# A change to a kernel

A Trainium2 kernel in raw Bass. Each change is traced through the code before it is run; then its result is given, and at the end why.

## The inputs

From the reference program:

~~~python
D_MODEL = 1024
BATCH = 1
SEQ = 512
DEPTH = 2
CHUNK = 64
EPS = 1e-6
ATT_HEAD_DIM = 64
ATT_Q_HEADS = 8
ATT_KV_HEADS = 2
ATT_GROUP = ATT_Q_HEADS // ATT_KV_HEADS
WINDOW = 128
SGU_BLOCK = 128
SGU_GROUPS = 8
SGU_GROUP_DIM = 64
SGU_WIDTH = SGU_GROUPS * SGU_GROUP_DIM
Q_W = ATT_Q_HEADS * ATT_HEAD_DIM
KV_W = ATT_KV_HEADS * ATT_HEAD_DIM
IN_W = Q_W + 2 * KV_W + 2 * SGU_WIDTH
MIX_W = Q_W + SGU_WIDTH
D_FF = 4 * D_MODEL
kernel_name = "hybrid_swa_sink_alibi_gmlp_block"
_drawn_inputs = setup_inputs
def setup_inputs(seed: int = 0) -> dict:
    key = jax.random.key(seed)
    ks = jax.random.split(key, 12)
    f32 = jnp.float32
    x = jax.random.normal(ks[0], (BATCH, SEQ, D_MODEL), f32)
    norm_mix = 1.0 + 0.05 * jax.random.normal(ks[1], (DEPTH, D_MODEL), f32)
    w_in = jax.random.normal(ks[2], (DEPTH, D_MODEL, IN_W), f32) * D_MODEL ** -0.5
    sinks = 0.5 * jax.random.normal(ks[3], (DEPTH, ATT_Q_HEADS), f32)
    w_s = jax.random.normal(ks[4], (DEPTH, SGU_GROUPS, SGU_BLOCK, SGU_BLOCK), f32) * SGU_BLOCK ** -0.5
    b_s = 1.0 + 0.1 * jax.random.normal(ks[5], (DEPTH, SGU_GROUPS, SGU_BLOCK), f32)
    w_o = jax.random.normal(ks[6], (DEPTH, MIX_W, D_MODEL), f32) * MIX_W ** -0.5
    norm_ffn = 1.0 + 0.05 * jax.random.normal(ks[7], (DEPTH, D_MODEL), f32)
    w_up = jax.random.normal(ks[8], (DEPTH, D_MODEL, D_FF), f32) * D_MODEL ** -0.5
    w_down = jax.random.normal(ks[9], (DEPTH, D_FF, D_MODEL), f32) * D_FF ** -0.5
    norm_final = 1.0 + 0.05 * jax.random.normal(ks[10], (D_MODEL,), f32)
    return {"x": x, "norm_mix": norm_mix, "w_in": w_in, "sinks": sinks,
            "w_s": w_s, "b_s": b_s, "w_o": w_o, "norm_ffn": norm_ffn,
            "w_up": w_up, "w_down": w_down, "norm_final": norm_final}
def setup_inputs(seed=0):
    import zlib
    import numpy as np
    out = dict(_drawn_inputs(seed))
    spreads = {}
    factors = {'sinks': 6.901}
    for name, (base, spread) in spreads.items():
        noise = np.random.default_rng([zlib.crc32(name.encode()), seed]).standard_normal(out[name].shape)
        drawn = base * np.exp(spread * noise) if base else spread * noise
        out[name] = __import__('jax').numpy.asarray(drawn.astype(out[name].dtype))
    for name, factor in factors.items():
        out[name] = (out[name] * factor).astype(out[name].dtype)
    return out
~~~

## The kernel

This version passes the check below. Parts that the changes do not touch are left out, as marked.

~~~python
from contextlib import ExitStack
import concourse.bass as bass
from concourse import mybir
F32 = mybir.dt.float32
F32R = mybir.dt.float32r
ALU = mybir.AluOpType
ACT = mybir.ActivationFunctionType
AX = mybir.AxisListType
P = 128
DEPTH = 2
SEQ = 512
D = 1024
KC = D // P
CHUNK = 64
NCH = SEQ // CHUNK
HD = 64
HQ = 8
NT = SEQ // P
GROUPS = 8
FF = 4 * D
QUARTERS = FF // D
# ... lines 22 to 25 left out
HALF = SEQ // 2
A12, A11, A22, F1, F7, F2, F5, F6, A21 = range(9)
FACTORS = 7
M3, M4, M2, M1, M6, M5, M7 = range(7)
PRODUCTS = ((A11, 0, ((0, 0, 1), (1, 0, 1))), (A22, 1, ((0, 1, 1), (1, 1, 1))), (F2, 2, ((1, 1, 1), (1, 0, -1))),
            (F1, 0, ((0, 1, 1), (1, 0, 1))), (F6, 1, ((1, 0, 1),)), (F5, 2, ((0, 0, 1), (0, 1, -1))),
            (F7, 0, ((0, 1, 1),)))
READ_BEFORE = {M1: M3, M6: M4, M5: M2, M7: M1}
# ... lines 34 to 87 stand in the diff
    return True
LOWS_BY_DVE = [0]
# ... lines 90 to 128 stand in the diff
            return ctx.enter_context(nc.sbuf_tensor(name, shape, dt))
        def sem(name):
            return ctx.enter_context(nc.semaphore(name))
        whi = sb("whi", [P, SLOTS, D], F32R)
        wlo = sb("wlo", [P, SLOTS, D], F32R)
# ... lines 134 to 156 stand in the diff
        xlo = sb("xlo", [P, KC, SEQ], F32R)
# ... lines 158 to 178 left out
        sspart = sb("sspart", [P, 2])
# ... lines 180 to 186 stand in the diff
        const_landed = sem("const_landed")
# ... lines 188 to 195 left out
        w_used = sem("w_used")
# ... lines 197 to 202 left out
        xlo_ready = sem("xlo_ready")
        tile_done = sem("tile_done")
        x_added = sem("x_added")
# ... lines 206 to 217 left out
        vband_taken = sem("vband_taken")
# ... lines 219 to 226 stand in the diff
        gelu_ready = sem("gelu_ready")
# ... lines 228 to 233 left out
        vn_ready = sem("vn_ready")
# ... lines 235 to 242 stand in the diff
        weights_summed = sem("weights_summed")
# ... lines 244 to 251 left out
        def bank(l, i):
            return banks[i ^ 4 if l % 2 else i]
        def mixbuf(pr):
            return (vt if pr % 2 else kt)[:, CHUNK:]
# ... lines 256 to 258 left out
            return hid[:, 4 * (i % 2):4 * (i % 2) + 4, :].rearrange("p f k -> p (f k)")
# ... lines 260 to 266 stand in the diff
            if low_by_vector(n):
                engine.wait_ge(low_by_dve, LOWS_BY_DVE[n + 1])
            else:
                engine.wait_ge(low_by_pool, n + 1 - LOWS_BY_DVE[n + 1])
        block = ctx.enter_context(nc.Block())
        @block.sync
        def _(sp):
            def load(row, slot):
                sp.dma_start(raw_at(slot), weights[row]).then_inc(raw_landed[slot], 16)
            def load_mix(l, pos):
                if pos >= 4:
                    wait_low(sp, nth(l, pos - 4))
                elif l:
                    wait_low(sp, nth(l - 1, down_pos(QUARTERS - 1, M7 if pos < 2 else M6, pos % 2)))
                load(l * LAYER_ROWS + pos, mix_slot(pos))
            def load_up(l, q, i):
# ... lines 283 to 302 stand in the diff
                if n:
                    sp.wait_ge(xn_ready, n * NT)
                sp.dma_start(gbc[:, :], gains[n:n + 1, :].broadcast_to([P, D])).then_inc(gain_landed, 16)
            def load_gate(l):
                lo, hi = slice(0, CHUNK), slice(CHUNK, P)
# ... lines 308 to 316 left out
            sp.dma_start(bias[:, :, :].rearrange("p c k -> p (c k)"), alibi).then_inc(const_landed, 16)
            for r in range(2):
# ... lines 319 to 330 stand in the diff
                    for r in (M2, M5, M3, M4, M6, M7):
# ... lines 332 to 346 left out
        def _(pool):
            pool.memset(eps[:, 0:1], EPS)
            pool.memset(eps[:, 1:2], 4 * EPS).then_inc(eps_set, 1)
            def low(n):
                pool.wait_ge(whi_ready, n + 1)
# ... lines 352 to 364 stand in the diff
                    for r in (M3, M4, M6, M7):
# ... lines 366 to 368 left out
        def _(pe):
            def three(o, hi, lo, n, wc, tokens, first, last, weights_move):
                s = n % SLOTS
                if weights_move:
                    pe.matmul(o, hi[:, tokens], wlo[:, s, wc], start=first, stop=False)
                    pe.matmul(o, hi[:, tokens], whi[:, s, wc], start=False, stop=False)
                    return pe.matmul(o, lo[:, tokens], whi[:, s, wc], start=False, stop=last)
                pe.matmul(o, wlo[:, s, wc], hi[:, tokens], start=first, stop=False)
                pe.matmul(o, whi[:, s, wc], hi[:, tokens], start=False, stop=False)
                return pe.matmul(o, whi[:, s, wc], lo[:, tokens], start=False, stop=last)
# ... lines 379 to 386 left out
            def turn(norm, i):
                l = norm // 2
                pe.wait_ge(xn_ready, norm * NT + i + 1)
                if i >= 2:
                    pe.wait_ge(xlo_ready, norm * 8 + (i - 2) * 2 + 2)
                for b in range(2):
                    for c in range(4):
                        mm = pe.transpose(turn_bank(l, i, b)[:, tok(c)], xn(i)[:, tok(4 * b + c)], ident[:, :])
                    mm.then_inc(turned, 1)
            def gate_values(l, s4, places):
                n = nth(l, GV_POS + s4)
                wait_low(pe, n)
                for i in places:
# ... lines 400 to 404 left out
                    for b in range(2):
                        mm = three(bank(l, 4 + i)[:, :], xhi[:, 2 * s4 + b, :], xlo[:, 2 * s4 + b, :], n,
                                   slice(b * 512, (b + 1) * 512), tokens, s4 == 0 and b == 0, s4 == 3 and b == 1, True)
                    if i == NT - 1:
# ... lines 409 to 459 stand in the diff
                            product_banks(l, q, r, k)
                        mm = product_step(l, q, r, j, k)
                        if k == 0 and j == PAIRS - 1:
                            mm.then_inc(tile_done, 1)
                    if j % 2:
                        mm.then_inc(w_used, 1)
            def last_products(l, q, after):
                for k in range(2):
# ... lines 468 to 473 stand in the diff
                            if k == 0 and j == PAIRS - 1:
                                mm.then_inc(tile_done, 1)
                            if k == 1 and j % 2:
                                mm.then_inc(w_used, 1)
                        after(2 * k + r - M5)
# ... lines 479 to 524 left out
            def mix_positions(l, pr):
                pe.wait_ge(pt_taken, l * 8 + (pr + 1))
                for t in range(NT):
                    for r in range(2):
                        g = 2 * pr + r
                        mm = pe.matmul(sgu_bank(l, pr)[r * HD:(r + 1) * HD, tok(t)],
                                       gv[:, t, g * HD:(g + 1) * HD], wst[:, g, :], start=True, stop=True)
# ... lines 532 to 538 stand in the diff
                            mm = pe.matmul(bank(l, 4 + b)[part, (n % 2) * 256:(n % 2 + 1) * 256],
                                           vband[:, n, part], band[:, 2 * half:2 * half + 2, n, :],
                                           start=True, stop=True)
# ... lines 542 to 550 stand in the diff
                return columns(bank(l, up_bank(q, i)), nth(l, up_pos(q, i)), xhi, xlo, tokens)
# ... lines 552 to 558 left out
            for l in range(DEPTH):
# ... lines 560 to 601 left out
                def turn_others(kc):
                    if kc == 2:
                        turn_probs(l, 2)
                    if kc == 5:
# ... lines 606 to 621 stand in the diff
                up(l, 0, 2, early)
                for m in range(3):
                    up(l, 0, m, late).then_inc(w_used, 1)
# ... lines 625 to 635 left out
        def _(act):
# ... lines 637 to 646 stand in the diff
                    elif r in (M2, M5):
                        act.wait_ge(raw_landed[slot], 16 * block_loads(l, q, r, g))
# ... lines 649 to 652 left out
                if n >= SLOTS:
                    act.wait_ge(w_used, n - SLOTS + 1)
                act.activation(whi[:, n % SLOTS, :], raw_at(slot), ACT.Copy).then_inc(whi_ready, 1)
            def squares(norm, i):
# ... lines 657 to 668 stand in the diff
                act.activation(rt[:, c:c + 1], ss[:, c:c + 1], ACT.Sqrt, scale=1.0 / D, bias=eps[:, 0:1]) \
                    .then_inc(root_ready, 1)
            def turned_high(norm, i):
                l, t = norm // 2, order(norm)[i]
                for b in range(2):
                    act.wait_ge(turned, norm * 8 + i * 2 + b + 1)
                    act.copy(xhi[:, 4 * b:4 * b + 4, tok(t)],
                             turn_bank(l, i, b)[:, :].rearrange("p (c k) -> p c k", c=4)).then_inc(xhi_ready, 1)
# ... lines 677 to 693 left out
            for l in range(DEPTH):
                def hi(pos):
                    high(nth(l, pos))
# ... lines 697 to 725 left out
                def take_values():
                    for nh in range(2):
                        act.wait_ge(vband_filled, l * 2 + (nh + 1))
                        act.copy(vband[:, 4 * nh:4 * nh + 4, :],
                                 bank(l, 4 + nh)[:, :].rearrange("p (n k) -> p n k", n=4)).then_inc(vband_taken, 1)
                def take_turned(ci):
                    c = C_ORDER[ci]
                    for f in range(2 * ci, 2 * ci + 2):
# ... lines 734 to 746 stand in the diff
                gelu_square(2)
# ... lines 748 to 781 left out
# ... lines 782 to 816 stand in the diff
                    high(first)
# ... lines 818 to 823 left out
                    squares(norm, 3)
# ... lines 825 to 831 stand in the diff
                    act.activation(z[:, i % 2, :], bank(l, up_bank(q, i))[:, :], ACT.Relu).then_inc(relu_ready, 1)
# ... lines 833 to 838 left out
                def a11_high(q, j):
                    act.wait_ge(hid_ready, (l * QUARTERS + q) * KC + 2 * j + 1)
                    act.copy(fhi[:, 0, j, :], hid[:, A11, :]).then_inc(hid_hi, 1)
# ... lines 842 to 876 left out
        def _(dve):
# ... lines 878 to 883 left out
            def normed(norm, i):
                t, c = order(norm)[i], norm * NT + i
                close(norm, i)
                if i >= 2:
                    dve.wait_ge(turned, norm * 8 + (i - 2) * 2 + 2)
                dve.scalar_tensor_tensor(xn(i), xt[:, t, :], rr[:, c:c + 1], gbc[:, :], ALU.mult, ALU.mult) \
                    .then_inc(xn_ready, 1)
            def turned_low(norm, i):
                l, t = norm // 2, order(norm)[i]
                for b in range(2):
                    dve.wait_ge(xhi_ready, norm * 8 + i * 2 + b + 1)
                    dve.tensor_tensor(xlo[:, 4 * b:4 * b + 4, tok(t)],
                                      turn_bank(l, i, b)[:, :].rearrange("p (c k) -> p c k", c=4),
                                      xhi[:, 4 * b:4 * b + 4, tok(t)], ALU.subtract).then_inc(xlo_ready, 1)
            def low(n):
                dve.wait_ge(whi_ready, n + 1)
                dve.tensor_tensor(wlo[:, n % SLOTS, :], raw_at(raw_slot(n)), whi[:, n % SLOTS, :], ALU.subtract) \
                    .then_inc(low_by_dve, 1)
# ... lines 902 to 914 left out
            for l in range(DEPTH):
# ... lines 916 to 987 left out
                def mixed(pr):
                    dve.wait_ge(sgu_filled, l * 4 + (pr + 1))
                    if pr >= 2:
                        dve.wait_ge(sgu_ready, l * 4 + (pr - 1))
                    dve.tensor_tensor(mixbuf(pr).rearrange("p (t i) -> p t i", t=NT),
                                      sgu_bank(l, pr)[:, :].rearrange("p (t i) -> p t i", t=NT),
                                      bsb[:, pr:pr + 1, :].broadcast_to([P, NT, P]), ALU.add).then_inc(sgu_taken, 1)
# ... lines 995 to 1014 stand in the diff
                dve.memset(kt[:, 0:CHUNK], 0.0)
                dve.memset(vt[:, 0:CHUNK], 0.0).then_inc(pads_set, 1)
# ... lines 1017 to 1054 left out
                product(0)
# ... lines 1056 to 1089 stand in the diff
                    dve.tensor_tensor(flo[:, 0, j, :], hid[:, A11, :], fhi[:, 0, j, :], ALU.subtract).then_inc(hid_lo, 1)
                def factors(q, j):
                    dve.wait_ge(hid_ready, (l * QUARTERS + q) * KC + 2 * j + 2)
# ... lines 1093 to 1105 left out
                def low_down(q, r, g):
# ... lines 1107 to 1114 stand in the diff
                        dve.wait_ge(tile_done, tiled_down(l, q, r))
                    else:
                        dve.wait_ge(w_used, nth(l, down_pos(q, r, 1)) + 1)
# ... lines 1118 to 1127 left out
                def add_both(q, r):
# ... lines 1129 to 1133 left out
                    for row, col, sign in PRODUCTS[r][2]:
                        wait_block(q, r, 1, row, col)
                        block = xt[:, 2 * row:2 * row + 2, col * 512:(col + 1) * 512]
# ... lines 1137 to 1142 stand in the diff
                    factors(q, 0)
# ... lines 1144 to 1175 left out
                    if q < QUARTERS - 1:
# ... lines 1177 to 1180 left out
                        low_up(q + 1, 2)
# ... lines 1182 to 1202 stand in the diff
                dve.scalar_tensor_tensor(xt[:, t, :], xt[:, t, :], rr[:, c:c + 1], gbc[:, :], ALU.mult, ALU.mult) \
# ... lines 1204 to 1218 left out
def kernel(**inputs):
# ... lines 1220 to 1223 left out
    L = DEPTH
    qw, kvw, sw = HQ * HD, 2 * HD, GROUPS * HD
# ... lines 1226 to 1229 left out
    at = [qw, qw + kvw, qw + 2 * kvw, qw + 2 * kvw + sw, qw + 2 * kvw + 2 * sw]
    k_cols, v_cols, u_cols, gv_cols = (w_in[:, :, s:e] for s, e in zip(at, at[1:]))
# ... lines 1232 to 1242 stand in the diff
    mlp = np.concatenate([up, down], axis=2).reshape(L, -1, P, D)
    stream = np.concatenate([gv_part, tiles(k_cols), tiles(q_cols), tiles(v_cols), tiles(u_cols), wo, mlp],
                            axis=1).reshape(L * LAYER_ROWS, P, D)
# ... lines 1246 to 1271 left out
~~~

## The check

Each version is built for the chip and then run in the instruction-level simulator with its race detector on. The run must end, and the outputs must be finite and agree with the reference within bounds. A version can fail by a data race, a semaphore race, a deadlock, NaN or inf, wrong values, a read of memory that it has not written, or a refusal by the build. The simulator fills memory that was never written with NaN and refuses most reads of bytes that still belong to an earlier tile.

## Change 1, to the kernel above

~~~diff
--- before.py
+++ after.py
@@ -34,54 +34,69 @@
 PAIRS = KC // 2
 UP_ORDER = (0, 4, 1, 5, 2, 6, 3, 7)
 UP_BANKS = ((2, 3, 0, 1), (1, 3, 0, 2))
-GV_POS, K_POS, Q_POS, V_POS, U_POS, WO_POS, MLP_POS = 0, 4, 5, 9, 10, 14, 22
+GV_POS, K_POS, Q_POS, V_POS, U_POS, WO_POS, MLP_POS = 0, 4, 5, 9, 10, 14, 28
 PER_QUARTER = KC + 2 * len(PRODUCTS)
 PER_LAYER = MLP_POS + QUARTERS * PER_QUARTER
 SLOTS = 5
 WARM = 6
 REWARM = 2
-RAW_SLOTS = 8
+RAW_SLOTS = 10
 B11, B12, B21, B22 = range(4)
 PRODUCT_SLOT = (0, 2, 4, 4, 0, 6, 2)
+WO_SLOT = (0, 2, 0, 0, 8, 2, 0)
 PRODUCT_BLOCKS = ((B11, B21), (B22, B12), (B12,), None, (B11, B12), (B21,), (B22, B21))
-MIX_LOADS = (5, 5, 6, 6, 0, 0, 0, 0)
-QUARTER_LOADS = (4, 4, 4, 4, 1, 1, 1, 1)
+MIX_LOADS = (6, 6, 6, 6, 0, 0, 0, 0, 1, 1)
+QUARTER_LOADS = (4, 4, 4, 4, 1, 1, 1, 1, 0, 0)
+WO_LOADS = {0: 4, 1: 5, 2: 5, 4: 1, 5: 6, 6: 6}
+WO_ADDS = (2, 2, 1, 1, 0, 0, 0, 0, 1, 1)
 QUARTER_ADDS = 2
 QUARTER_ROWS = 2 * KC
-LAYER_ROWS = MLP_POS + QUARTERS * QUARTER_ROWS
-MIX_PAIRS = ((4, 5), (6, 0), (1, 2), (3, 7))
+MLP_ROW = WO_POS + KC
+LAYER_ROWS = MLP_ROW + QUARTERS * QUARTER_ROWS
+WO_PAIRS = (1, 0, 2, 3, 1, 2, 3)
+WO_READ_BEFORE = {M6: M3, M5: M2, M7: M1}
 C_ORDER = (0, 2, 1, 3)
+ATTEND_ORDER = (2, 3, 0, 1)
 NORMS = 2 * DEPTH + 1
 def nth(l, pos):
     return l * PER_LAYER + pos
 def up_pos(q, i):
     return MLP_POS + q * PER_QUARTER + i
 def down_pos(q, r, g):
-    return MLP_POS + q * PER_QUARTER + KC + 2 * r + g
-def wo_pos(h, g):
-    return WO_POS + h * 4 + g
+    return (MLP_POS + q * PER_QUARTER + KC if q >= 0 else WO_POS) + 2 * r + g
+def product_slot(q, r):
+    return PRODUCT_SLOT[r] if q >= 0 else WO_SLOT[r]
 def loads(l, slot):
     return l * (MIX_LOADS[slot] + QUARTERS * QUARTER_LOADS[slot])
 def mix_slot(pos):
     return (pos + 2) % 4
 def block_loads(l, q, r, g):
-    slot = PRODUCT_SLOT[r] + g
+    slot = product_slot(q, r) + g
+    if q < 0:
+        return loads(l, slot) + WO_LOADS[r]
     late = 4 if r in (M6, M7) else 3 if r in (M3, M4) else 1
     return loads(l, slot) + MIX_LOADS[slot] + q * QUARTER_LOADS[slot] + late
 def block_adds(l, q, r):
-    return (l * QUARTERS + q) * QUARTER_ADDS + (2 if r in (M6, M7) else 1)
+    slot = product_slot(q, r)
+    before = l * (WO_ADDS[slot] + (QUARTERS * QUARTER_ADDS if slot < 4 else 0))
+    if q < 0:
+        return before + (2 if r == M7 else 1)
+    return before + WO_ADDS[slot] + q * QUARTER_ADDS + (2 if r in (M6, M7) else 1)
 def up_loads(l, q, i):
     return loads(l, i % 4) + MIX_LOADS[i % 4] + q * QUARTER_LOADS[i % 4] + i // 4 + 1
 def raw_slot(n):
     l, pos = divmod(n, PER_LAYER)
+    if pos < WO_POS:
+        return mix_slot(pos)
     if pos < MLP_POS:
-        return mix_slot(pos)
+        return WO_SLOT[(pos - WO_POS) // 2] + pos % 2
     i = (pos - MLP_POS) % PER_QUARTER
     return i % 4 if i < KC else PRODUCT_SLOT[(i - KC) // 2] + i % 2
+WO_LOW_BY_VECTOR = (down_pos(-1, M2, 1), down_pos(-1, M1, 0), down_pos(-1, M1, 1), down_pos(-1, M5, 0), down_pos(-1, M7, 0))
 def low_by_vector(n):
     l, pos = divmod(n, PER_LAYER)
     if pos < MLP_POS:
-        return n < 2
+        return n < 2 or pos in WO_LOW_BY_VECTOR
     q, i = divmod(pos - MLP_POS, PER_QUARTER)
     if i < KC:
         return q > 0 or i > 4
@@ -90,39 +105,37 @@
 for _n in range(DEPTH * PER_LAYER):
     LOWS_BY_DVE.append(LOWS_BY_DVE[-1] + low_by_vector(_n))
 def block_row(l, q, b, g):
-    return l * LAYER_ROWS + MLP_POS + q * QUARTER_ROWS + KC + 2 * b + g
+    return l * LAYER_ROWS + (MLP_ROW + q * QUARTER_ROWS + KC if q >= 0 else WO_POS) + 2 * b + g
 def summed_weights(l, q, g):
-    return (l * QUARTERS + q) * 2 + g + 1
+    return (l * (QUARTERS + 1) + q + 1) * 2 + g + 1
 def order(norm):
-    return (2, 3, 0, 1) if norm and norm % 2 == 0 else (0, 1, 2, 3)
+    return (2, 3, 0, 1) if norm else (0, 1, 2, 3)
 def adds_of(r):
     return len(PRODUCTS[r][2])
 ADDS_DOWN = 2 * sum(adds_of(r) for r in range(len(PRODUCTS)))
-ADDS = 2 * NT + QUARTERS * ADDS_DOWN
-TILED = 2 * (NT - 1) + QUARTERS * len(PRODUCTS)
-def added(l, h, t):
-    return l * ADDS + h * NT + t + 1
+ADDS = (QUARTERS + 1) * ADDS_DOWN
+TILED = (QUARTERS + 1) * len(PRODUCTS)
+def last_of_stage(q):
+    return q in (-1, QUARTERS - 1)
 def added_down(l, q, r, k):
     i = 2 * sum(adds_of(p) for p in range(r)) + (k + 1) * adds_of(r)
-    if q == QUARTERS - 1 and r == M5:
+    if last_of_stage(q) and r == M5:
         i += k * adds_of(M7)
-    elif q == QUARTERS - 1 and r == M7:
+    elif last_of_stage(q) and r == M7:
         i -= (1 - k) * adds_of(M5)
-    return l * ADDS + 2 * NT + q * ADDS_DOWN + i
+    return l * ADDS + (q + 1) * ADDS_DOWN + i
 def by_tiles(q, r):
-    return q == QUARTERS - 1 and r in (M6, M5, M7)
+    return last_of_stage(q) and r in (M6, M5, M7)
 def added_block(l, q, r, k, i):
     if by_tiles(q, r):
         return added_down(l, q, r, k) - adds_of(r) + i + 1
     return added_down(l, q, r, 1) - 2 * adds_of(r) + 2 * (i + 1)
-def tiled(l, h, t):
-    return l * TILED + h * (NT - 1) + t + 1
 def tiled_down(l, q, r):
-    return l * TILED + 2 * (NT - 1) + q * len(PRODUCTS) + r + 1
+    return l * TILED + (q + 1) * len(PRODUCTS) + r + 1
 def up_bank(q, i):
     return 2 * UP_BANKS[q % 2][i // 2] + i % 2
 def down_bank(q, r, k):
-    return 2 * UP_BANKS[q % 2][PRODUCTS[r][1]] + k
+    return 2 * (UP_BANKS[q % 2][PRODUCTS[r][1]] if q >= 0 else WO_PAIRS[r]) + k
 def build(nc, x, gains, weights, sinks, ws, bs, alibi, ident_in, out):
     with ExitStack() as ctx:
         def sb(name, shape, dt=F32):
@@ -134,23 +147,26 @@
         with ExitStack() as mixer:
             def sbm(name, shape, dt=F32):
                 return mixer.enter_context(nc.sbuf_tensor(name, shape, dt))
-            ahi = sbm("ahi", [P, KC, SEQ], F32R)
-            alo = sbm("alo", [P, KC, SEQ], F32R)
             qt = sbm("qt", [P, NCH, 4, CHUNK])
-            vband = sbm("vband", [P, NCH, P])
-            band = sbm("band", [P, 4, NCH, P])
+            gv = sbm("gv", [P, NT, SEQ])
             ut = sbm("ut", [P, 4, SEQ])
-            gv = sbm("gv", [P, NT, SEQ])
             pp = sbm("pp", [P, 2, SEQ])
             sq = sbm("sq", [P, 2, SEQ])
-            kt = sbm("kt", [P, CHUNK + SEQ])
-            vt = sbm("vt", [P, CHUNK + SEQ])
+            sbm("rest_1", [P, D])
+            band = sbm("band", [P, 4, NCH, P])
+            vband = sbm("vband", [P, NCH, P])
+            mixed_at = sbm("mixed_at", [P, 4, PAIRS, HALF])
+            differ = sbm("differ", [P, 2, PAIRS, HALF])
+            with ExitStack() as gating:
+                kt = gating.enter_context(nc.sbuf_tensor("kt", [P, CHUNK + SEQ], F32))
+                vt = gating.enter_context(nc.sbuf_tensor("vt", [P, CHUNK + SEQ], F32))
+            rawm = sbm("rawm", [P, 2, D])
         fhi = sb("fhi", [P, FACTORS, PAIRS, HALF], F32R)
         flo = sb("flo", [P, FACTORS, PAIRS, HALF], F32R)
         hid = sb("hid", [P, A21 + 1, HALF])
         z = sb("z", [P, 2, SEQ])
-        rawx = sb("rawx", [P, RAW_SLOTS - 4, D])
-        sb("rest", [P, 896])
+        rawx = sb("rawx", [P, 4, D])
+        sb("rest_2", [P, 768])
         raw = sb("raw", [P, 4, D])
         xt = sb("xt", [P, NT, D])
         xhi = sb("xhi", [P, KC, SEQ], F32R)
@@ -180,7 +196,7 @@
         bank_pairs = [ctx.enter_context(nc.psum_tensor(f"bank_pair{i}", [P, 2, 512], F32)) for i in range(4)]
         banks = [bank_pairs[i // 2][:, i % 2, :] for i in range(8)]
         raw_landed = [sem(f"raw_landed{s}") for s in range(RAW_SLOTS)]
-        sum_landed = [sem(f"sum_landed{s}") for s in range(4)]
+        sum_landed = {s: sem(f"sum_landed{s}") for s in (0, 1, 2, 3, 8, 9)}
         x_landed = [sem(f"x_landed{t}") for t in range(NT)]
         gain_landed = sem("gain_landed")
         ident_landed = sem("ident_landed")
@@ -219,8 +235,14 @@
         pt_filled = sem("pt_filled")
         pt_taken = sem("pt_taken")
         pv_filled = sem("pv_filled")
-        att_hi = sem("att_hi")
-        att_lo = sem("att_lo")
+        att_copied = sem("att_copied")
+        a11_hi = sem("a11_hi")
+        a11_lo = sem("a11_lo")
+        a22_hi = sem("a22_hi")
+        a22_lo = sem("a22_lo")
+        differ_ready = sem("differ_ready")
+        differ_hi = sem("differ_hi")
+        differ_lo = sem("differ_lo")
         square_ready = sem("square_ready")
         poly_ready = sem("poly_ready")
         tanh_ready = sem("tanh_ready")
@@ -235,8 +257,6 @@
         sgu_filled = sem("sgu_filled")
         sgu_taken = sem("sgu_taken")
         sgu_ready = sem("sgu_ready")
-        sgu_hi = sem("sgu_hi")
-        sgu_lo = sem("sgu_lo")
         relu_ready = sem("relu_ready")
         hid_ready = sem("hid_ready")
         factors_ready = sem("factors_ready")
@@ -260,7 +280,7 @@
         def turn_bank(l, i, b):
             return bank(l, 2 * (i % 2) + b)
         def raw_at(slot):
-            return raw[:, slot, :] if slot < 4 else rawx[:, slot - 4, :]
+            return raw[:, slot, :] if slot < 4 else rawx[:, slot - 4, :] if slot < 8 else rawm[:, slot - 8, :]
         def tok(t):
             return slice(t * P, (t + 1) * P)
         def wait_low(engine, n):
@@ -283,20 +303,26 @@
                 if i >= 4:
                     wait_low(sp, nth(l, up_pos(q, i - 4)))
                 elif q == 0:
-                    wait_low(sp, nth(l, MLP_POS - 4 + i))
+                    wait_low(sp, nth(l, down_pos(-1, M7 if i < 2 else M5, i % 2)))
                 else:
                     wait_low(sp, nth(l, down_pos(q - 1, M6 if i < 2 else M7, i % 2)))
-                load(l * LAYER_ROWS + MLP_POS + q * QUARTER_ROWS + i, i % 4)
+                load(l * LAYER_ROWS + MLP_ROW + q * QUARTER_ROWS + i, i % 4)
             def load_block(l, q, r, g):
-                if r in (M3, M4):
+                if q < 0 and r in (M3, M4):
+                    wait_low(sp, nth(l, WO_POS - 4 + WO_SLOT[r] + g))
+                elif q < 0 and r == M6:
+                    sp.wait_ge(sgu_ready, l * 4 + 4)
+                elif q < 0:
+                    wait_low(sp, nth(l, down_pos(q, {M2: M3, M5: M4, M7: M1}[r], g)))
+                elif r in (M3, M4):
                     wait_low(sp, nth(l, up_pos(q, 4 + PRODUCT_SLOT[r] + g)))
                 elif r in (M6, M7):
                     wait_low(sp, nth(l, down_pos(q, M3 if r == M6 else M4, g)))
                 elif q == 0:
-                    sp.wait_ge(w_used, nth(l, wo_pos(1, 3)) + 1)
+                    sp.wait_ge(w_used, nth(l, down_pos(-1, M7, 1)) + 1)
                 else:
                     wait_low(sp, nth(l, down_pos(q - 1, M1 if r == M2 else M5, g)))
-                load(block_row(l, q, PRODUCT_BLOCKS[r][0], g), PRODUCT_SLOT[r] + g)
+                load(block_row(l, q, PRODUCT_BLOCKS[r][0], g), product_slot(q, r) + g)
             def load_x(t):
                 sp.dma_start(xt[:, t, :], x[t]).then_inc(x_landed[t], 16)
             def load_gain(n):
@@ -319,12 +345,15 @@
                 src = sinks[:, r].rearrange("(a l) c -> a (l c)", a=1).broadcast_to([HD, DEPTH * 4])
                 sp.dma_start(sink[r * HD:(r + 1) * HD, :], src).then_inc(const_landed, 16)
             for l in range(DEPTH):
-                for pos in range(4 if l == 0 else 0, MLP_POS):
+                for pos in range(4 if l == 0 else 0, WO_POS):
                     load_mix(l, pos)
                     if pos == K_POS:
                         load_gate(l)
                     if pos == U_POS:
                         load_gain(2 * l + 1)
+                for r in (M3, M4, M2, M5, M6, M7):
+                    for g in range(2):
+                        load_block(l, -1, r, g)
                 for q in range(QUARTERS):
                     for i in range(KC):
                         load_up(l, q, i)
@@ -352,13 +381,29 @@
                 pool.tensor_tensor(wlo[:, n % SLOTS, :], raw_at(raw_slot(n)), whi[:, n % SLOTS, :], ALU.subtract) \
                     .then_inc(low_by_pool, 1)
             def add_block(l, q, r, g):
-                slot = PRODUCT_SLOT[r] + g
+                slot = product_slot(q, r) + g
                 pool.wait_ge(raw_landed[slot], 16 * block_loads(l, q, r, g))
                 pool.dma_start(raw_at(slot), weights[block_row(l, q, PRODUCT_BLOCKS[r][1], g)], accum_op=ALU.add) \
                     .then_inc(sum_landed[slot], 16)
             for l in range(DEPTH):
-                for pos in range(2 if l == 0 else 0, MLP_POS):
+                for pos in range(2 if l == 0 else 0, U_POS + 2):
                     low(nth(l, pos))
+                for r in (M3, M4):
+                    for g in range(2):
+                        add_block(l, -1, r, g)
+                    low(nth(l, U_POS + 2 + r - M3))
+                for r in (M3, M4):
+                    for g in range(2):
+                        low(nth(l, down_pos(-1, r, g)))
+                low(nth(l, down_pos(-1, M2, 0)))
+                for r in (M6, M7):
+                    for g in range(2):
+                        add_block(l, -1, r, g)
+                    if r == M6:
+                        for g in range(2):
+                            low(nth(l, down_pos(-1, M6, g)))
+                low(nth(l, down_pos(-1, M5, 1)))
+                low(nth(l, down_pos(-1, M7, 1)))
                 for q in range(QUARTERS):
                     for i in range(5 if q == 0 else 0):
                         low(nth(l, up_pos(q, i)))
@@ -409,51 +454,37 @@
                         mm.then_inc(w_used, 1)
                     elif s4 == 3:
                         mm.then_inc(gv_done, 1)
-            def mixed_half(l, before_chunk):
-                for g in range(4):
-                    n = nth(l, wo_pos(0, g))
-                    wait_low(pe, n)
-                    for t in range(NT):
-                        for b in range(2):
-                            kc = MIX_PAIRS[g][b]
-                            if t == 0:
-                                before_chunk(kc)
-                            mm = three(bank(l, t)[:, :], ahi[:, kc, :], alo[:, kc, :], n,
-                                       slice(b * 512, (b + 1) * 512), tok(t), g == 0 and b == 0, g == 3 and b == 1, True)
-                        if g == 3 and t < NT - 1:
-                            mm.then_inc(tile_done, 1)
-                    mm.then_inc(w_used, 1)
-            def mixed_tiles(l, after_tile):
-                for t in range(NT):
-                    for g in range(4):
-                        n = nth(l, wo_pos(1, g))
-                        if t == 0:
-                            wait_low(pe, n)
-                        for b in range(2):
-                            kc = MIX_PAIRS[g][b]
-                            mm = three(bank(l, 4 + t)[:, :], ahi[:, kc, :], alo[:, kc, :], n,
-                                       slice(b * 512, (b + 1) * 512), tok(t), g == 0 and b == 0, g == 3 and b == 1, True)
-                        if t == NT - 1:
-                            mm.then_inc(w_used, 1)
-                    if t < NT - 1:
-                        mm.then_inc(tile_done, 1)
-                    after_tile(t)
             def product_step(l, q, r, j, k):
                 f = PRODUCTS[r][0]
                 return three(bank(l, down_bank(q, r, k))[:, :], fhi[:, f - A11, j, :], flo[:, f - A11, j, :],
                              nth(l, down_pos(q, r, j // 2)), slice((j % 2) * 512, (j % 2 + 1) * 512), tok(k),
                              j == 0, j == PAIRS - 1, True)
             def product_banks(l, q, r, k):
-                if r in READ_BEFORE:
-                    p = READ_BEFORE[r]
+                if q < 0 and r == M3:
+                    pe.wait_ge(gelu_ready, l * 8 + 6)
+                elif q < 0 and r == M4:
+                    pe.wait_ge(gelu_ready, l * 8 + 8)
+                elif q < 0 and r in (M2, M1):
+                    pe.wait_ge(att_copied, l * 4 + 4)
+                elif r in (READ_BEFORE if q >= 0 else WO_READ_BEFORE):
+                    p = READ_BEFORE[r] if q >= 0 else WO_READ_BEFORE[r]
                     pe.wait_ge(x_added, added_block(l, q, p, k, adds_of(p) - 1))
                 else:
                     pe.wait_ge(relu_ready, (l * QUARTERS + q) * KC + 2 * PRODUCTS[r][1] + k + 1)
+            def mixed_factor(l, r, j):
+                if r == M3 and j in (0, PAIRS - 1):
+                    pe.wait_ge(a11_lo, l * 2 + (2 if j else 1))
+                elif r == M4 and j == 0:
+                    pe.wait_ge(a22_lo, l + 1)
+                elif r > M4 and j == 0:
+                    pe.wait_ge(differ_lo, l * 5 + r - M4)
             def product(l, q, r):
                 for j in range(PAIRS):
                     if j % 2 == 0:
                         wait_low(pe, nth(l, down_pos(q, r, j // 2)))
-                    if r in (M3, M4):
+                    if q < 0:
+                        mixed_factor(l, r, j)
+                    elif r in (M3, M4):
                         pe.wait_ge(hid_lo, ((l * QUARTERS + q) * PAIRS + j) * 2 + (2 if r == M4 else 1))
                     for k in range(2):
                         if j == 0:
@@ -468,6 +499,8 @@
                     for r in (M5, M7):
                         product_banks(l, q, r, k)
                         for j in range(PAIRS):
+                            if k == 0 and q < 0:
+                                mixed_factor(l, r, j)
                             if k == 0 and j % 2 == 0:
                                 wait_low(pe, nth(l, down_pos(q, r, j // 2)))
                             mm = product_step(l, q, r, j, k)
@@ -532,7 +565,7 @@
                 mm.then_inc(sgu_filled, 1)
             def attend(l):
                 pe.wait_ge(pt_taken, l * 8 + 8)
-                for b in range(4):
+                for b in ATTEND_ORDER:
                     for n in range(2 * b, 2 * b + 2):
                         for half in range(2):
                             part = slice(half * HD, (half + 1) * HD)
@@ -542,9 +575,9 @@
                     mm.then_inc(pv_filled, 1)
             def up(l, q, i, tokens=slice(0, SEQ)):
                 if q == 0:
-                    pe.wait_ge(xlo_ready, (2 * l + 1) * 8 + tokens.stop // P * 2)
-                    if tokens.start == 0 and i < 4:
-                        pe.wait_ge(x_added, added(l, 1, i))
+                    pe.wait_ge(xlo_ready, (2 * l + 1) * 8 + (4 if tokens.start else 8))
+                    if tokens.stop == SEQ and i < 4:
+                        pe.wait_ge(x_added, added_down(l, -1, M5 if i < 2 else M7, i % 2))
                 elif i >= 2:
                     p = (M6, M5, M7)[i // 2 - 1]
                     pe.wait_ge(x_added, added_block(l, q - 1, p, i % 2, adds_of(p) - 1))
@@ -606,16 +639,10 @@
                         turn_probs(l, 3)
                 project(l, U_POS + 3, turn_others)
                 attend(l)
-                def mixed(kc):
-                    if kc >= 4:
-                        pe.wait_ge(sgu_lo, l * 4 + (kc - 4 + 1))
-                    else:
-                        pe.wait_ge(att_lo, l * 4 + 4)
-                pe.wait_ge(gelu_ready, l * 8 + 8)
-                mixed_half(l, mixed)
-                pe.wait_ge(att_lo, l * 4 + 4)
-                mixed_tiles(l, lambda t: turn(2 * l + 1, t - 1) if t else None)
-                early, late = slice(0, HALF), slice(HALF, SEQ)
+                for r in (M3, M4, M2, M1, M6):
+                    product(l, -1, r)
+                last_products(l, -1, lambda i: turn(2 * l + 1, i - 1) if i else None)
+                late, early = slice(0, HALF), slice(HALF, SEQ)
                 up(l, 0, 0, early)
                 up(l, 0, 1, early)
                 turn(2 * l + 1, 3)
@@ -637,10 +664,10 @@
             def high(n):
                 l, pos = divmod(n, PER_LAYER)
                 slot = raw_slot(n)
-                if pos < MLP_POS:
+                if pos < WO_POS:
                     act.wait_ge(raw_landed[slot], 16 * (loads(l, slot) + pos // 4 + 1))
                 else:
-                    q, i = divmod(pos - MLP_POS, PER_QUARTER)
+                    q, i = divmod(pos - MLP_POS, PER_QUARTER) if pos >= MLP_POS else (-1, pos - WO_POS + KC)
                     r, g = divmod(i - KC, 2)
                     if i < KC:
                         act.wait_ge(raw_landed[slot], 16 * up_loads(l, q, i))
@@ -657,12 +684,9 @@
                 l, t, c = norm // 2, order(norm)[i], norm * NT + i
                 if norm == 0:
                     act.wait_ge(x_landed[t], 16)
-                elif norm % 2:
-                    act.wait_ge(x_added, added(l, 1, i))
-                elif i < 2:
-                    act.wait_ge(x_added, added_down(l - 1, QUARTERS - 1, M6, i))
                 else:
-                    act.wait_ge(x_added, added_down(l - 1, QUARTERS - 1, M7, i - 2))
+                    at, q = (l, -1) if norm % 2 else (l - 1, QUARTERS - 1)
+                    act.wait_ge(x_added, added_down(at, q, M6, i) if i < 2 else added_down(at, q, M7, i - 2))
                 act.activation(z[:, :, :].rearrange("p a k -> p (a k)"), xt[:, t, :], ACT.Square,
                                accum_out=ss[:, c:c + 1]).then_inc(summed, 1)
                 act.wait_ge(summed, c + 1)
@@ -734,13 +758,21 @@
                         act.wait_ge(pt_filled, l * 8 + (f + 1))
                         act.copy(band[:, c, 4 * (f % 2):4 * (f % 2) + 4, :],
                                  bank(l, 4 + (f + 2) % 4)[:, :].rearrange("p (n k) -> p n k", n=4)).then_inc(pt_taken, 1)
-                def product_high(pr):
-                    act.wait_ge(sgu_ready, l * 4 + (pr + 1))
-                    act.copy(ahi[:, 4 + pr, :], sq[:, pr % 2, :]).then_inc(sgu_hi, 1)
-                def attended_high(b):
-                    act.wait_ge(pv_filled, l * 4 + (b + 1))
-                    act.copy(ahi[:, 0:4, tok(b)].rearrange("p t (n q) -> p t n q", n=2),
-                             bank(l, 4 + b)[:, :].rearrange("p (n t q) -> p t n q", n=2, t=4)).then_inc(att_hi, 1)
+                def a11_high(part):
+                    chunks = slice(0, 3) if part == 0 else slice(3, 4)
+                    act.wait_ge(sgu_ready, l * 4 + chunks.stop)
+                    act.copy(fhi[:, 0, chunks, :], mixed_at[:, 0, chunks, :]).then_inc(a11_hi, 1)
+                def attended(i):
+                    b = ATTEND_ORDER[i]
+                    act.wait_ge(pv_filled, l * 4 + (i + 1))
+                    act.copy(mixed_at[:, 2 + b // 2, :, tok(b % 2)].rearrange("p t (n q) -> p t n q", n=2),
+                             bank(l, 4 + b)[:, :].rearrange("p (n t q) -> p t n q", n=2, t=4)).then_inc(att_copied, 1)
+                def a22_high():
+                    act.wait_ge(att_copied, l * 4 + 2)
+                    act.copy(fhi[:, 1, :, :], mixed_at[:, 3, :, :]).then_inc(a22_hi, 1)
+                def difference_high(r):
+                    act.wait_ge(differ_ready, l * 5 + r - M4)
+                    act.copy(fhi[:, PRODUCTS[r][0] - A11, :, :], differ[:, r % 2, :, :]).then_inc(differ_hi, 1)
                 gelu_square(0)
                 gelu_square(1)
                 tanh(0)
@@ -782,35 +814,33 @@
                 hi(17)
                 gelu_square(6)
                 tanh(6)
-                product_high(0)
-                product_high(1)
                 take_turned(2)
                 take_turned(3)
-                product_high(2)
+                a11_high(0)
                 gelu_square(7)
-                attended_high(0)
+                attended(0)
                 tanh(7)
-                attended_high(1)
-                attended_high(2)
-                attended_high(3)
-                product_high(3)
-                hi(18)
+                attended(1)
+                a22_high()
+                attended(2)
+                attended(3)
+                a11_high(1)
+                hi(down_pos(-1, M2, 0))
                 act.activation(root[:, :], eps[:, 0:1], ACT.Sqrt)
-                for g in range(1, 4):
-                    hi(wo_pos(1, g))
-                def close_mixer(norm, first):
-                    for t in range(NT):
-                        if t:
-                            turned_high(norm, t - 1)
-                        squares(norm, t)
-                        if t == 1:
-                            high(first)
-                        if t == 2:
-                            high(first + 1)
-                            high(first + 2)
-                    high(first + 3)
-                    turned_high(norm, NT - 1)
-                    high(first + 4)
+                difference_high(M2)
+                hi(down_pos(-1, M2, 1))
+                difference_high(M1)
+                hi(down_pos(-1, M1, 0))
+                hi(down_pos(-1, M1, 1))
+                difference_high(M6)
+                hi(down_pos(-1, M6, 0))
+                difference_high(M5)
+                hi(down_pos(-1, M6, 1))
+                difference_high(M7)
+                hi(down_pos(-1, M5, 0))
+                hi(down_pos(-1, M5, 1))
+                hi(down_pos(-1, M7, 0))
+                hi(down_pos(-1, M7, 1))
                 def close_layer(norm, first):
                     squares(norm, 0)
                     squares(norm, 1)
@@ -825,7 +855,7 @@
                     high(first + 3)
                     turned_high(norm, 3)
                     high(first + 4)
-                close_mixer(2 * l + 1, nth(l, up_pos(0, 0)))
+                close_layer(2 * l + 1, nth(l, up_pos(0, 0)))
                 def hidden(q, i):
                     c = (l * QUARTERS + q) * KC + i
                     act.wait_ge(w_used, nth(l, up_pos(q, i)) + 1)
@@ -995,20 +1025,29 @@
                 def product(pr):
                     dve.wait_ge(gelu_ready, l * 8 + (4 + pr + 1))
                     dve.wait_ge(sgu_taken, l * 4 + (pr + 1))
-                    if pr >= 2:
-                        dve.wait_ge(sgu_lo, l * 4 + (pr - 1))
-                    dve.scalar_tensor_tensor(sq[:, pr % 2, :], mixbuf(pr), 0.5, ut[:, pr, :],
+                    by_block = lambda ap: ap.rearrange("p (b t) -> p b t", b=2)
+                    dve.scalar_tensor_tensor(mixed_at[:, 0:2, pr, :], by_block(mixbuf(pr)), 0.5, by_block(ut[:, pr, :]),
                                              ALU.mult, ALU.mult).then_inc(sgu_ready, 1)
-                def sgu_low(pr):
-                    dve.wait_ge(sgu_hi, l * 4 + (pr + 1))
-                    dve.tensor_tensor(alo[:, 4 + pr, :], sq[:, pr % 2, :], ahi[:, 4 + pr, :], ALU.subtract) \
-                        .then_inc(sgu_lo, 1)
-                def attended_low(b):
-                    dve.wait_ge(att_hi, l * 4 + (b + 1))
-                    dve.tensor_tensor(alo[:, 0:4, tok(b)].rearrange("p t (n q) -> p t n q", n=2),
-                                      bank(l, 4 + b)[:, :].rearrange("p (n t q) -> p t n q", n=2, t=4),
-                                      ahi[:, 0:4, tok(b)].rearrange("p t (n q) -> p t n q", n=2),
-                                      ALU.subtract).then_inc(att_lo, 1)
+                def a11_mixed_low(part):
+                    chunks = slice(0, 3) if part == 0 else slice(3, 4)
+                    dve.wait_ge(a11_hi, l * 2 + part + 1)
+                    dve.tensor_tensor(flo[:, 0, chunks, :], mixed_at[:, 0, chunks, :], fhi[:, 0, chunks, :],
+                                      ALU.subtract).then_inc(a11_lo, 1)
+                def a22_mixed_low():
+                    dve.wait_ge(a22_hi, l + 1)
+                    dve.tensor_tensor(flo[:, 1, :, :], mixed_at[:, 3, :, :], fhi[:, 1, :, :], ALU.subtract) \
+                        .then_inc(a22_lo, 1)
+                def difference(r):
+                    a11, a21, a12, a22 = (mixed_at[:, i, :, :] for i in range(4))
+                    one, other = {M2: (a21, a22), M1: (a11, a22), M6: (a21, a11), M5: (a12, a11), M7: (a12, a22)}[r]
+                    dve.wait_ge(att_copied, l * 4 + 4)
+                    dve.wait_ge(sgu_ready, l * 4 + 4)
+                    dve.tensor_tensor(differ[:, r % 2, :, :], one, other, ALU.subtract).then_inc(differ_ready, 1)
+                def difference_low(r):
+                    f = PRODUCTS[r][0] - A11
+                    dve.wait_ge(differ_hi, l * 5 + r - M4)
+                    dve.tensor_tensor(flo[:, f, :, :], differ[:, r % 2, :, :], fhi[:, f, :, :], ALU.subtract) \
+                        .then_inc(differ_lo, 1)
                 def gate_tile(i):
                     gate(i, gv[:, order(2 * l)[i], :])
                 poly(0)
@@ -1056,34 +1095,13 @@
                 product(1)
                 mixed(2)
                 mixed(3)
-                sgu_low(0)
-                sgu_low(1)
                 product(2)
-                sgu_low(2)
+                a11_mixed_low(0)
                 poly(7)
-                attended_low(0)
                 gate(7, ut[:, 3, :])
                 product(3)
-                attended_low(1)
-                attended_low(2)
-                attended_low(3)
-                sgu_low(3)
-                def add(h, t):
-                    if t < NT - 1:
-                        dve.wait_ge(tile_done, tiled(l, h, t))
-                    else:
-                        dve.wait_ge(w_used, nth(l, wo_pos(h, 3)) + 1)
-                    cols = slice(h * 512, (h + 1) * 512)
-                    dve.tensor_tensor(xt[:, t, cols], bank(l, 4 * h + t)[:, :], xt[:, t, cols], ALU.add) \
-                        .then_inc(x_added, 1)
-                for t in range(NT):
-                    add(0, t)
-                for t in range(NT):
-                    add(1, t)
-                    if t:
-                        turned_low(2 * l + 1, t - 1)
-                    normed(2 * l + 1, t)
-                turned_low(2 * l + 1, NT - 1)
+                a11_mixed_low(1)
+                a22_mixed_low()
                 def a11_low(q, j):
                     c = (l * QUARTERS + q) * PAIRS + j
                     dve.wait_ge(hid_hi, 2 * c + 1)
@@ -1107,8 +1125,8 @@
                     low(nth(l, down_pos(q, r, g)))
                 def sum_m1(q, g):
                     wait_low(dve, nth(l, down_pos(q, M2, g)))
-                    dve.wait_ge(raw_landed[PRODUCT_SLOT[M5] + g], 16 * block_loads(l, q, M5, g))
-                    b12, b21 = raw_at(PRODUCT_SLOT[M1] + g), raw_at(PRODUCT_SLOT[M5] + g)
+                    dve.wait_ge(raw_landed[product_slot(q, M5) + g], 16 * block_loads(l, q, M5, g))
+                    b12, b21 = raw_at(product_slot(q, M1) + g), raw_at(product_slot(q, M5) + g)
                     dve.tensor_tensor(b12, b12, b21, ALU.subtract).then_inc(weights_summed, 1)
                 def add_product(q, r, k):
                     if k == 0:
@@ -1137,6 +1155,42 @@
                         pair = bank_pairs[(down_bank(q, r, 0) ^ 4 if l % 2 else down_bank(q, r, 0)) // 2]
                         dve.tensor_tensor(block, block, pair[:, :, :], ALU.add if sign > 0 else ALU.subtract) \
                             .then_inc(x_added, 2)
+                def close_stage(q, norm):
+                    normed(norm, 0)
+                    normed(norm, 1)
+                    add_product(q, M5, 0)
+                    turned_low(norm, 0)
+                    add_product(q, M7, 0)
+                    normed(norm, 2)
+                    add_product(q, M5, 1)
+                    turned_low(norm, 1)
+                    add_product(q, M7, 1)
+                    turned_low(norm, 2)
+                    normed(norm, 3)
+                    turned_low(norm, 3)
+                difference(M2)
+                difference(M1)
+                low_down(-1, M2, 1)
+                difference_low(M2)
+                sum_m1(-1, 0)
+                sum_m1(-1, 1)
+                difference_low(M1)
+                low_down(-1, M1, 0)
+                difference(M6)
+                low_down(-1, M1, 1)
+                add_both(-1, M3)
+                difference_low(M6)
+                difference(M5)
+                add_both(-1, M4)
+                difference_low(M5)
+                difference(M7)
+                add_both(-1, M2)
+                low_down(-1, M5, 0)
+                difference_low(M7)
+                add_both(-1, M1)
+                low_down(-1, M7, 0)
+                add_both(-1, M6)
+                close_stage(-1, 2 * l + 1)
                 for q in range(QUARTERS):
                     a11_low(q, 0)
                     low_up(q, 5)
@@ -1182,21 +1236,11 @@
                         low_up(q + 1, 3)
                         add_both(q, M7)
                         low_up(q + 1, 4)
-                norm, last = 2 * l + 2, QUARTERS - 1
+                last = QUARTERS - 1
                 add_both(last, M6)
                 if l < DEPTH - 1:
-                    normed(norm, 0)
-                    normed(norm, 1)
-                    add_product(last, M5, 0)
-                    turned_low(norm, 0)
-                    add_product(last, M7, 0)
-                    normed(norm, 2)
-                    add_product(last, M5, 1)
-                    turned_low(norm, 1)
-                    add_product(last, M7, 1)
-                    turned_low(norm, 2)
-                    normed(norm, 3)
-                    turned_low(norm, 3)
+                    close_stage(last, 2 * l + 2)
+            norm = NORMS - 1
             def scaled(i):
                 close(norm, i)
                 t, c = order(norm)[i], norm * NT + i
@@ -1232,11 +1276,8 @@
     gv_part = rows(gv_cols).reshape(L, 4, 2, P, sw).transpose(0, 1, 3, 2, 4).reshape(L, 4, P, D)
     w_o = a["w_o"]
     att_rows = w_o[:, :qw].reshape(L, 2, 4, HD, D).transpose(0, 2, 1, 3, 4).reshape(L, qw, D)
-    wo = np.concatenate([att_rows, w_o[:, qw:]], axis=1).reshape(L, KC, P, 2, 512)
-    by_half = lambda w, pairs: np.stack(
-        [np.stack([np.concatenate([w[:, i, :, h], w[:, j, :, h]], axis=-1) for i, j in pairs], axis=1)
-         for h in range(2)], axis=1).reshape(L, 8, P, D)
-    wo = by_half(wo, MIX_PAIRS)
+    wo = np.concatenate([w_o[:, qw:], att_rows], axis=1).reshape(L, 2, 2, 2, P, 2, 512)
+    wo = wo.transpose(0, 1, 5, 2, 4, 3, 6).reshape(L, 8, P, D)
     up = tiles(a["w_up"]).reshape(L, QUARTERS, KC, P, D)[:, :, list(UP_ORDER)]
     down = a["w_down"].reshape(L, QUARTERS, 2, 2, 2, P, 2, 512)
     down = down.transpose(0, 1, 2, 6, 3, 5, 4, 7).reshape(L, QUARTERS, 8, P, D)
~~~

### Trace

1. Hunks in diff order.
- Tables: MLP_POS goes 22 to 28, RAW_SLOTS 8 to 10. New WO_SLOT, WO_LOADS, WO_ADDS, MLP_ROW and WO_LOW_BY_VECTOR; `q == -1` now names the output projection, done with the seven products.
- Counters: `block_row`, `summed_weights`, `order`, `added_down`, `tiled_down`, `down_bank`.
- SBUF: `ahi`/`alo` go; `mixed_at`, `differ`, `rawm` and the pads come. `kt`/`vt` lie under `rawm`.
- Semaphores: `sum_landed` becomes a dict; `att_copied`, `a11_*`, `a22_*` and `differ_*` replace `att_*` and `sgu_hi`/`sgu_lo`.
- SP: `load_up` and `load_block` waits, and the load order M3, M4, M2, M5, M6, M7.
- Pool: lows to position 11, then adds and lows interleaved.
- PE: mixed halves become products; `attend` takes ATTEND_ORDER; `up` waits change.
- ACT: `high`, `squares`, `a11_high`, `attended`, `difference_high`.
- DVE: `product` writes `mixed_at`; differences, lows, `close_stage`.
- Host: the layout of `wo`.

2. Load counts. `mix_slot(pos)` is (pos+2)%4. Slot 0 takes positions 2, 6, 10 (three loads), then M3 (4th), M2 (5th), M7 (6th). Slot 1 matches with 3, 7, 11. Slot 2 takes 0, 4, 8, 12 (four), then M4 (5th), M5 (6th). Slot 3 takes 1, 5, 9, 13, then M4 and M5. WO_LOADS `{0: 4, 1: 5, 2: 5, 4: 1, 5: 6, 6: 6}` and MIX_LOADS 6, 6, 6, 6 agree; M6 alone uses slots 8 and 9.

3. Add counts. Slots 0 and 1 get M3 and M7 (2 each), slots 2 and 3 get M4 (1), slots 8 and 9 get M6 (1): WO_ADDS agrees. `summed_weights` gives two per stage over five stages; the counts hold.

4. SBUF byte offsets from the mixer's start. `qt` 0, `gv` 8192, `ut` 16384, `pp` 24576, `sq` 28672, `rest_1` 32768, `band` 36864, `vband` 53248, `mixed_at` 57344, `differ` 73728, `kt` 81920, `rawm` 81920 to 90112. The overlay has `fhi` 0, `flo` 28672, `hid` 57344, `z` 66560, `rawx` 70656, `rest_2` 87040 to 90112. Both ends meet at 90112, so `raw` is not overlapped.

5. Does the M6 load overwrite live `kt`/`vt`? `load_block` waits `sp.wait_ge(sgu_ready, l * 4 + 4)`, reached by `product(3)`, the last printed reader of `mixbuf`. That wait closes it.

6. Pool lows, layer 0. `low_by_vector` for `pos < MLP_POS` is `n < 2 or pos in WO_LOW_BY_VECTOR`; that tuple holds 19, 20, 21, 24, 26. So Pool owes 2 to 18, 22, 23, 25, 27. Its loop `range(2 if l == 0 else 0, U_POS + 2)` does 2 to 11: ten increments of `low_by_pool`.

7. Trip r = M3 on Pool. `add_block(l, -1, M3, 0)` waits for slot 0's 4th load. SP issues that after `wait_low(sp, nth(l, WO_POS - 4 + WO_SLOT[r] + g))` = position 10, low_by_pool >= 11 - 2 = 9: met. For g = 1, position 11 needs 10: met. Both adds can be issued, then `low(nth(l, U_POS + 2 + r - M3))` does position 12, giving 11.

8. Trip r = M4 on Pool. With M4 = 1, WO_SLOT[M4] = 2. For g = 0, SP waits for position 14 - 4 + 2 + 0 = 12, low_by_pool >= 13 - 2 = 11: met. The load lands in slot 2 and `add_block(l, -1, M4, 0)` proceeds.

9. For g = 1, SP's load into slot 3 waits for position 14 - 4 + 2 + 1 = 13, that is low_by_pool >= 14 - 2 = 12. Pool is at 11. Its next call is `add_block(l, -1, M4, 1)`, which begins `pool.wait_ge(raw_landed[slot], 16 * block_loads(l, q, r, g))` with slot 3 and 16 * 5 = 80.

10. Can raw_landed[3] reach 80 without that load? By step 2, slot 3 has positions 1, 5, 9, 13 before it: 64. The 5th is exactly the M4, g = 1 load. No printed earlier load or extra increment of slot 3 exists, and the passing numbering of mix loads gives 64 too.

11. Can position 13 be lowered elsewhere? It is not in WO_LOW_BY_VECTOR, and `wait_low` takes `low_by_pool` for it. Pool's `low(13)` is the statement after the inner g loop, for r = M4, so it comes after `add_block(M4, 1)`. The wait stands on Pool's own instruction stream ahead of `low(13)`; the Trainium skill's account of engines gives each its own stream and program counter, so Pool cannot pass its wait.

12. Therefore SP waits for Pool's `low(13)`, and Pool waits for SP's load that follows that wait. The cycle is closed in layer 0 and does not depend on timing. ACT may convert position 13 into `whi`, but this increments `whi_ready`, which neither blocked wait reads.

13. Does the M3 trip have the same shape? It does not: its slots 0 and 1 come from positions 10 and 11, both lowered before the loop. Only M4's second half is one low short.

14. Remaining Pool order: 14 to 17, 18, M6 adds, 22, 23, M7 adds, 25, 27 is ascending, as `wait_low`'s counting needs. DVE's 19, 20, 21, 24, 26 ascend too. These never run past 13 on Pool.

15. PE products: `WO_READ_BEFORE` covers M6, M5, M7, and M1 takes `att_copied`. w_used rises in the order M3, M4, M2, M1, M6, then M5, M7 in the last pass, matching `nth`. Nothing here feeds Pool.

16. Is `flo[:, 0]` over `sq` safe? `a11_mixed_low(0)` writes 28672 to 31744, reaching `sq[:, 1]` at 30720. The lines that would say whether `sq` is live then are left out, so this stays open.

17. Weighing: step 16 is only a possibility on unseen lines. Steps 8 to 12 rest wholly on printed lines and hold on every schedule: SP and Pool block on each other at the second M4 half in layer 0, before any output can be produced. The forecast is a deadlock.

Verdict before the run: it deadlocks (chance of passing: 3 in 100).

### Result

The version deadlocked.

~~~text
DeadlockException: Deadlock detected!
simulate(): machine quiescent with 21 timeline(s) still parked — deadlock:
  Core 0: PL waits for SP, SP waits for PL.
  Core 0: PL is stuck at I-539 (DMACopy, kernel.py:386): raw_landed3 (Sem103) is 64 and must be >= 80. SP
~~~

## Trying a fix

Steps 8 to 12 found it: the message's `raw_landed3`, 64 against 80, is Pool's wait in `add_block(l, -1, M4, 1)`, and the "SP" it waits for is held at position 13. The message is cut after "SP". Pool must lower position 13 before the M4 adds.

~~~diff
--- before.py
+++ after.py
@@ -392,5 +392,7 @@
                     for g in range(2):
                         add_block(l, -1, r, g)
-                    low(nth(l, U_POS + 2 + r - M3))
+                    if r == M3:
+                        for g in range(2):
+                            low(nth(l, U_POS + 2 + g))
                 for r in (M3, M4):
                     for g in range(2):
~~~

Pool now does positions 12 and 13 after the M3 adds, so `low_by_pool` reaches 12 and SP can issue both M4 loads before Pool waits for them. The lows stay ascending and their number is unchanged. `low(13)` needs only ACT's conversion, which likely precedes position 14. The later M6 and M7 adds have no such cycle. The main risk is a fault hidden so far, such as `flo[:, 0]` over `sq`. Chance of passing: 69 in 100.

The patched version passed the check.

The pass confirms that the cycle is gone in both layers; it says nothing about a chip, where the patched version was not run. The patch cures the fault. "Pool must lower position 13 before the M4 adds" is too wide: only the second add needs it, and the patch puts the first after `low(13)` as well. The place of ACT's conversion was a guess at left-out lines.

## Why change 1 failed

The rule comes from the code: an engine may not wait for an event that depends on a later instruction of its own stream. Before the change Pool had finished all its lows of a layer below `MLP_POS` before that layer's first `add_block`, so none of the layer's adds stood in front of one of those lows. A chip would hang too (not run): the Trainium skill's page on debugging hangs lists unsatisfiable semaphore waits as a cause.

The trace in hindsight. The forecast was right, by the real cause. Steps 8 to 12 decided it. The close of step 15, "Nothing here feeds Pool", is too wide: ACT's `high` waits on `w_used` before it raises `whi_ready`, and Pool's `low` waits on `whi_ready`, so PE's products do feed Pool's later lows; this does not touch the cycle.

Step 16 rests on left-out lines and stays open: `flo[:, 0]` does cover `sq` (28672 to 32768), and the lines of the changed kernel that use `sq` are not printed. The patched version leaves that layout alone and passed, so the simulator met no fault there; this settles nothing about a chip. Step 5 speaks only of printed readers.

To carry over. When an engine's stream interleaves waits for another queue's loads with the work that frees the load buffers, count, for every trip of the loop and both halves, the increments issued before each wait; here the second half needed one increment that came only after it.
